# A change to a kernel

A Trainium2 kernel in Tile. Each change is traced through the code before it is run; then its result is given, and at the end why.

## The inputs

From the reference program:

~~~python
D_MODEL = 1024
BATCH = 1
SEQ = 2048
DEPTH = 1
SWA_HEAD_DIM = 64
SWA_HEADS = (D_MODEL // 2) // SWA_HEAD_DIM
SWA_WIDTH = SWA_HEADS * SWA_HEAD_DIM
SWA_PATTERNS = ((128, 1), (512, 4), (2048, 16))
SWA_ROT_DIM = SWA_HEAD_DIM // 4
MLA_NOPE_DIM = 128
MLA_ROPE_DIM = 64
MLA_V_DIM = 128
MLA_QK_DIM = MLA_NOPE_DIM + MLA_ROPE_DIM
MLA_HEADS = (D_MODEL // 2) // MLA_V_DIM
MLA_WIDTH = MLA_HEADS * MLA_V_DIM
MLA_Q_RANK = D_MODEL // 4
MLA_KV_RANK = D_MODEL // 8
Q_BLOCK = 128
MIX_WIDTH = SWA_WIDTH + MLA_WIDTH
IN_SPLITS = (SWA_WIDTH, 2 * SWA_WIDTH, 3 * SWA_WIDTH,
             3 * SWA_WIDTH + MLA_Q_RANK,
             3 * SWA_WIDTH + MLA_Q_RANK + MLA_KV_RANK)
IN_WIDTH = 3 * SWA_WIDTH + MLA_Q_RANK + MLA_KV_RANK + MLA_ROPE_DIM
D_FF = 2816
CONV_WIDTH = 3
ROPE_THETA = 500000.0
LN_EPS = 1e-5
RMS_EPS = 1e-6
NEG_INF = -1e30
DEEPNORM_ALPHA = (2.0 * DEPTH) ** 0.25
DEEPNORM_BETA = (8.0 * DEPTH) ** -0.25
~~~

The reference program's inputs, by name, type and shape:

~~~text
x: float32 [1, 2048, 1024]
positions: int32 [1, 2048]
ln_emb_g: float32 [1024]
ln_emb_b: float32 [1024]
w_in: float32 [1, 1024, 1984]
q_norm_g: float32 [1, 256]
w_uq: float32 [1, 256, 768]
kv_norm_g: float32 [1, 128]
w_ukv: float32 [1, 128, 1024]
out_norm_g: float32 [1, 1024]
w_o: float32 [1, 1024, 1024]
ln1_g: float32 [1, 1024]
ln1_b: float32 [1, 1024]
w_up: float32 [1, 1024, 5632]
conv_w: float32 [1, 3, 5632]
conv_b: float32 [1, 5632]
w_down: float32 [1, 2816, 1024]
ln2_g: float32 [1, 1024]
ln2_b: float32 [1, 1024]
~~~

## The kernel

This version passes the check below. Parts that the changes do not touch are left out, as marked.

~~~python
import math
from contextlib import ExitStack
import numpy as np
import concourse.bass as bass
import concourse.tile as tile
from concourse import mybir
from concourse.masks import make_identity
from concourse._compat import with_exitstack
F32 = mybir.dt.float32
F32R = mybir.dt.float32r
I32 = mybir.dt.int32
AF = mybir.ActivationFunctionType
ALU = mybir.AluOpType
AX = mybir.AxisListType
PSUM = bass.MemoryType.PSUM
DRAM = bass.MemoryType.DRAM
P = 128
S = 2048
D = 1024
NT = S // P
SWA_H = 8
MLA_H = 4
# ... lines 23 to 43 left out
def split(eng, hi, lo, src):
    eng.tensor_scalar(hi, src, 1.0, 0.0, ALU.mult, ALU.add)
    eng.tensor_tensor(lo, src, hi.bitcast(F32), ALU.subtract)
def mm3(nc, out, a, b, start, stop):
    nc.tensor.matmul(out, a[0], b[0], start=start, stop=False)
    nc.tensor.matmul(out, a[0], b[1], start=False, stop=False)
    nc.tensor.matmul(out, a[1], b[0], start=False, stop=stop)
def rope_tables(tc, g, positions, pool, psum):
# ... lines 52 to 54 left out
    with tc.tile_pool(name="rt", bufs=1, reuse_waits="tile") as rt:
# ... lines 56 to 80 left out
        nc.scalar.activation(s2, ang, AF.Sin, scale=0.5)
        nc.scalar.activation(s4, ang, AF.Sin, scale=0.25)
# ... lines 83 to 99 left out
def phase_in(tc, g):
# ... lines 101 to 103 left out
    with ExitStack() as ctx:
        wp = ctx.enter_context(tc.tile_pool(name="in_w", bufs=1, reuse_waits="tile"))
        st = ctx.enter_context(tc.tile_pool(name="in_st", bufs=2, reuse_waits="tile"))
        xp = ctx.enter_context(tc.tile_pool(name="in_x", bufs=2, reuse_waits="tile"))
        xt = ctx.enter_context(tc.tile_pool(name="in_xt", bufs=3, reuse_waits="tile"))
        pt = ctx.enter_context(tc.tile_pool(name="in_pt", bufs=3, space=PSUM, reuse_waits="tile"))
        rope_tables(tc, g, g.positions, g.tab, pt)
        with tc.tile_pool(name="in_z", bufs=1, reuse_waits="tile") as zp:
# ... lines 112 to 115 left out
        op = ctx.enter_context(tc.tile_pool(name="in_o", bufs=2, reuse_waits="tile"))
        sm = ctx.enter_context(tc.tile_pool(name="in_sm", bufs=3, reuse_waits="tile"))
        pm = ctx.enter_context(tc.tile_pool(name="in_pm", bufs=5, space=PSUM, reuse_waits="tile"))
# ... lines 119 to 125 left out
        def load_w(j, part):
            raw = st.tile([P, 2, 512], F32, name="raw")
            ks = slice(2 * part, 2 * part + 2)
# ... lines 129 to 134 left out
        def norm(T, xs):
# ... lines 136 to 147 left out
            hi = xt.tile([P, 8, P], F32R, name="xhi")
            lo = xt.tile([P, 8, P], F32R, name="xlo")
            for b in range(2):
                ps = pt.tile([P, 512], F32, name="ptr")
                for k in range(4):
                    nc.tensor.transpose(ps[:, P * k:P * k + P], xs[:, 512 * b + P * k:512 * b + P * k + P], g.ident)
                h = hi[:, 4 * b:4 * b + 4, :].rearrange("p k c -> p (k c)")
                l = lo[:, 4 * b:4 * b + 4, :].rearrange("p k c -> p (k c)")
                nc.scalar.copy(h, ps)
                nc.vector.tensor_tensor(l, ps, h.bitcast(F32), ALU.subtract)
            return hi, lo
        def product(T, j, xT):
            w = GW[j]
            ps = pm.tile([P, 512], F32, name="pmm")
# ... lines 162 to 165 left out
            if j < 2:
                qk = op.tile([P, 8, 2, 64], F32, name="qk", bufs=3)
                pv = ps.rearrange("p (n d) -> p n d", n=8)
                for t in range(2):
                    nc.scalar.copy(qk[:, :, t, 16:64], pv[:, :, 16:64])
                nc.scalar.copy(qk[:, :, 0, 0:16], pv[:, :, 0:16])
                v = qk[:, :, 0, 0:16]
                rope(nc.vector, sm, [v, qk[:, :, 1, 0:16]], v, g.cos[:, T, ::4], g.sin[:, T, ::4], 8, 8, "rq")
                nc.sync.dma_start(g.qkd[j, P * T:P * T + P], qk.rearrange("p n t d -> p (n t d)"))
            elif j == 2:
                v = op.tile([P, 8, 2, 64], F32R, name="vv")
                pv = ps.rearrange("p (n d) -> p n d", n=8)
                nc.scalar.copy(v[:, :, 0, :], pv)
                nc.vector.tensor_tensor(v[:, :, 1, :], pv, v[:, :, 0, :].bitcast(F32), ALU.subtract)
                nc.sync.dma_start(g.vd[256 + P * T:256 + P * T + P, :], v.rearrange("p n t d -> p (n t d)").bitcast(F32))
            else:
                c = op.tile([P, 512], F32, name="cc")
                junk = op.tile([P, 256], F32, name="junk", bufs=1)
# ... lines 184 to 186 left out
                nc.vector.tensor_scalar(ss[:, 1:2], ss[:, 1:2], 2.0, 0.0, ALU.mult, ALU.add)
                r = rstd(nc, sm, ss, RMS_EPS, 1.0 / 256, 2, "cr")
                nc.vector.tensor_scalar(c[:, 0:256], ps[:, 0:256], r[:, 0:1], 0.0, ALU.mult, ALU.add)
                nc.vector.tensor_scalar(c[:, 256:384], ps[:, 256:384], r[:, 1:2], 0.0, ALU.mult, ALU.add)
                nc.scalar.copy(c[:, 384:448], ps[:, 384:448])
                v = c[:, 384:448].unsqueeze(1)
                rope(nc.gpsimd, sm, [v, c[:, 448:512].unsqueeze(1)], v, g.cos[:, T], g.sin[:, T], 1, 32, "rk")
                nc.sync.dma_start(g.cd[T], c)
        xs = [load_x(0), load_x(1)]
        for part in range(4):
            load_w(0, part)
        nc.scalar.dma_start(gb, g.ln_emb_g.unsqueeze(0).to_broadcast([P, D]))
        nc.scalar.dma_start(bb, g.ln_emb_b.unsqueeze(0).to_broadcast([P, D]))
        W = 3
        xT = {T: norm(T, xs[T] if T < 2 else load_x(T)) for T in range(W)}
        for j in range(4):
            if j:
                for part in range(4):
                    load_w(j, part)
            for T in range(W):
                product(T, j, xT[T])
        for T in range(W, NT):
# ... lines 209 to 262 stand in the diff
                    mm3(nc, ps[:, :256].rearrange("p (h c) -> p h c", h=4),
# ... lines 264 to 310 stand in the diff
    op = pool("o", 2)
# ... lines 312 to 340 stand in the diff
        nc.vector.reduce_max(nb, mx, axis=AX.X)
        nc.vector.tensor_scalar(nb, nb, -scale, 0.0, ALU.mult, ALU.add)
# ... lines 343 to 349 stand in the diff
                for i in range(2):
                    o = 256 * t + P * i
                    kt = 2 * c + t
                    nc.tensor.transpose(ps[:, o:o + P], parts[i][0][kt // 8][:, P * (kt % 8):P * (kt % 8) + P], g.ident)
            hi = pth.tile([P, 512], F32R, name="pt_hi")
            lo = pth.tile([P, 512], F32R, name="pt_lo")
            nc.scalar.copy(hi, ps)
# ... lines 357 to 371 stand in the diff
            nc.vector.tensor_tensor(r, den[:, 0:1], den[:, 1:2], ALU.add)
            nc.vector.reciprocal(r, r)
            nc.vector.tensor_scalar(o[:, i, :], ps[:, P * i:P * i + P], r, 0.0, ALU.mult, ALU.add)
        nc.sync.dma_start(g.od[blk:blk + 2, :, 512 + P * h:512 + P * h + P].rearrange("b p c -> p b c"), o)
    pend = None
# ... lines 377 to 398 stand in the diff
    for name, n, base in (("mid", 256, -64), ("all", P, 0)):
        m = pool.tile([P, n], F32, name=f"mask_{name}")
        nc.gpsimd.memset(m, 0.0)
        for sign in (1, -1):
            nc.gpsimd.affine_select(m, m, pattern=[[sign, n]], base=64 + sign * base, channel_multiplier=-sign,
                                    compare_op=ALU.is_ge, fill=NEG)
        masks[name] = m
    for c, name in enumerate(("first", "last")):
        e = pool.tile([P, 256], F32, name=f"mask_{name}")
        nc.gpsimd.tensor_copy(e, masks["mid"])
        nc.gpsimd.memset(e[:, 192 * c:192 * c + 64], NEG)
        masks[name] = e
    return masks
def swa(tc, g, ctx, ps_s, ps_t, ps_o):
    nc = tc.nc
    scale = 64 ** -0.5
    if True:
        def pool(name, bufs, **kw):
            return ctx.enter_context(tc.tile_pool(name="sw_" + name, bufs=bufs, reuse_waits="tile", **kw))
        cp = pool("c", 1)
        masks = swa_masks(tc, cp)
# ... lines 420 to 422 left out
        wp = pool("w", 2)
        op = pool("o", 1)
        st = pool("st", 2)
        def prep(h):
            qs = [sp.tile([P, S], F32R, name=n) for n in ("qhh", "qll")]
            ks = sp.tile([P, S + 512], F32R, name="kst")
            for a in (0, 256 + S):
                nc.gpsimd.memset(ks[:, a:a + 256].bitcast(F32), 0.0)
            for j in range(2):
                for c in range(4):
                    raw = lp.tile([P, 4, P], F32, name="raw")
                    nc.sync.dma_start(raw, g.qkd[j, 512 * c:512 * c + 512, P * h:P * h + P].rearrange("(T p) c -> p T c", p=P))
                    ps = ps_t.tile([P, 512], F32, name="pst")
                    for i in range(4):
                        nc.tensor.transpose(ps[:, P * i:P * i + P], raw[:, i, :], g.ident)
                    if j == 0:
                        hi, lo = [q[:, 512 * c:512 * c + 512] for q in qs]
                        nc.scalar.copy(hi, ps)
                        nc.vector.tensor_tensor(lo, ps, hi.bitcast(F32), ALU.subtract)
                    else:
# ... lines 443 to 448 stand in the diff
            v = vp.tile([P, 20, P], F32R, name="v")
            vf = v.bitcast(F32)
            if pat == 1:
                nc.sync.dma_start(vf[:, :17], g.vd[192:192 + 17 * P, cs].rearrange("(c p) d -> p c d", p=P))
            elif pat == 2:
                vv = g.vd[:, cs].rearrange("(c p q) d -> q p c d", p=P, q=4)
                for q in range(4):
                    nc.sync.dma_start(vf[:, 5 * q:5 * q + 5], vv[q])
            else:
                nc.sync.dma_start(vf[:, :16], g.vd[256:256 + S, cs].rearrange("(p r) d -> p r d", p=P))
            return v
        def operands(pat, gi, blk, qs, ks):
            if pat == 1:
                b = 4 * gi + blk
                side = "first" if b == 0 else "last" if b == 15 else "mid"
                return [q[:, P * b:P * b + P] for q in qs], ks[:, 192 + P * b:448 + P * b], side
            if pat == 2:
                side = "first" if blk == 0 else "last" if blk == 3 else "mid"
                o = 512 * blk + gi
                return [q[:, o:o + 509:4] for q in qs], ks[:, o:o + 1021:4], side
            r = 4 * gi + blk
            return [q[:, r::16] for q in qs], ks[:, 256 + r:256 + S:16], "all"
        def scores(pat, gi, qs, ks, mx, den):
            n = 256 if pat < 3 else P
            per = 512 // n
            sc = wp.tile([P, 4, 256], F32, name="sc")
            p = sc
            for bank in range(4 // per):
                ps = ps_s.tile([P, per, n], F32, name="pss")
                for i in range(per):
                    blk = bank * per + i
                    q, k, side = operands(pat, gi, blk, qs, ks)
                    for t in range(2):
                        nc.tensor.matmul(ps[:, i, :], q[t], k, start=t == 0, stop=t == 1)
                    nc.vector.tensor_tensor_reduce(out=sc[:, blk, :n], in0=ps[:, i, :], in1=masks[side], scale=1.0,
                                                   scalar=-3e38, op0=ALU.add, op1=ALU.max, accum_out=mx[:, blk:blk + 1])
            nb = st.tile([P, 4], F32, name="nb")
            nc.gpsimd.tensor_scalar(nb, mx, -scale, 0.0, ALU.mult, ALU.add)
            for blk in range(4):
                nc.scalar.activation(p[:, blk, :n], sc[:, blk, :n], AF.Exp, bias=nb[:, blk:blk + 1], scale=scale,
                                     accum_out=den[:, blk:blk + 1])
            return p
        def values(pat, gi, p, v, o):
            slots = 8 if pat < 3 else 4
            th = wp.tile([P, 8, P], F32R, name="th")
            tl = wp.tile([P, 8, P], F32R, name="tl")
            for bank in range(slots // 4):
                ps = ps_t.tile([P, 4, P], F32, name="pst")
                for i in range(4):
                    s_ = 4 * bank + i
                    src = p[:, s_ // 2, P * (s_ % 2):P * (s_ % 2) + P] if pat < 3 else p[:, s_, :P]
                    nc.tensor.transpose(ps[:, i, :], src, g.ident)
                hi, lo = th[:, 4 * bank:4 * bank + 4, :], tl[:, 4 * bank:4 * bank + 4, :]
                nc.scalar.copy(hi, ps)
                nc.vector.tensor_tensor(lo, ps, hi.bitcast(F32), ALU.subtract)
            po = ps_o.tile([P, 4, P], F32, name="pso")
            if pat == 3:
                for r in range(4):
                    for n, t in enumerate((th, tl)):
                        nc.tensor.matmul(po[:, r, :], v[:, 4 * gi + r, :], t[:, r, :], start=n == 0, stop=n == 1)
                nc.scalar.copy(o.rearrange("p (i r) -> p r i", r=16)[:, 4 * gi:4 * gi + 4, :], po)
                return
            for c in range(5):
                chunk = v[:, (4 if pat == 1 else 5) * gi + c, :]
                a, b = max(2 * c - 1, 0), min(2 * c + 1, 8)
                for n, t in enumerate((th, tl)):
                    nc.tensor.matmul(po[:, max(c - 1, 0):min(c + 1, 4), :], chunk, t[:, a:b, :],
                                     start=(c == 0 and n == 0), stop=(c == 4 and n == 1), skip_group_check=True)
            nc.scalar.copy(o[:, 512 * gi:512 * gi + 512] if pat == 1 else o[:, gi::4], po.rearrange("p b i -> p (b i)"))
        def combine(h, os, stats):
            s3 = st.tile([P, 3, 2, NT], F32, name="s3")
            nc.gpsimd.tensor_copy(s3[:, 0], stats[0])
            nc.sync.dma_start(g.std[h, 0].rearrange("t (b p q) -> p (t b) q", b=4, q=4),
                              stats[1].rearrange("p t (b q) -> p (t b) q", q=4))
            nc.sync.dma_start(g.std[h, 1].rearrange("t (p r) -> p t r", p=P), stats[2])
            rows = st.tile([64, P], F32, name="rows")
            nc.sync.dma_start(rows, g.std[h].rearrange("j t (T p) -> (j t T) p", p=P))
            ps = ps_t.tile([P, 512], F32, name="pst")
            nc.tensor.transpose(ps[:, :64], rows, g.ident[:64, :64])
            nc.vector.tensor_copy(s3[:, 1:3].rearrange("p j t n -> p (j t n)"), ps[:, :64])
            m = st.tile([P, NT], F32, name="cm")
            w = st.tile([P, 3, NT], F32, name="cw")
            d = st.tile([P, 3, NT], F32, name="cd")
            nc.vector.tensor_tensor(m, s3[:, 0, 0], s3[:, 1, 0], ALU.max)
            nc.vector.tensor_tensor(m, m, s3[:, 2, 0], ALU.max)
            nc.vector.tensor_tensor(w, s3[:, :, 0, :], bc(m, 3), ALU.subtract)
            nc.scalar.activation(w, w, AF.Exp, scale=scale)
            nc.vector.tensor_tensor(d, w, s3[:, :, 1, :], ALU.mult)
            nc.vector.tensor_tensor(m, d[:, 0], d[:, 1], ALU.add)
            nc.vector.tensor_tensor(m, m, d[:, 2], ALU.add)
            nc.vector.reciprocal(m, m)
            nc.vector.tensor_tensor(w, w, bc(m, 3), ALU.mult)
            for c in range(4):
                prod = []
                for j in range(3):
                    ps = ps_t.tile([P, 4, P], F32, name="pst")
                    for i in range(4):
                        T = 4 * c + i
                        nc.tensor.transpose(ps[:, i, :], os[j][:, P * T:P * T + P], g.ident)
                    t = st.tile([P, 4, P], F32, name="prod")
                    nc.vector.tensor_tensor(t, ps, w[:, j, 4 * c:4 * c + 4].unsqueeze(2).to_broadcast([P, 4, P]), ALU.mult)
                    if j:
# ... lines 551 to 561 stand in the diff
            for pat in (1, 2, 3):
                v = load_v(h, pat)
                for gi in range(4):
                    cs = slice(gi, None, 4) if pat == 2 else slice(4 * gi, 4 * gi + 4)
                    p = scores(pat, gi, qs, ks, stats[pat - 1][:, 0, cs], stats[pat - 1][:, 1, cs])
                    if pend is not None:
                        values(*pend)
# ... lines 569 to 582 stand in the diff
            i = 0 if lag[0] <= lag[1] else 1
            try:
                next(streams[i])
                done[i] += 1
            except StopIteration:
                streams[i] = None
def phase_out(tc, g):
    nc = tc.nc
    with ExitStack() as ctx:
        def pool(name, bufs, **kw):
            return ctx.enter_context(tc.tile_pool(name="out_" + name, bufs=bufs, reuse_waits="tile", **kw))
        wp = pool("w", 1)
        raws = pool("r", 2)
        xp = pool("x", 3)
        sm = pool("sm", 3)
        pt = pool("pt", 3, space=PSUM)
        pm = pool("pm", 4, space=PSUM)
        w = [wp.tile([P, 8, D], F32R, name=f"wo{i}") for i in range(2)]
        w_v = g.w_o[0].rearrange("(k p) c -> p k c", p=P)
        for k in range(8):
            raw = raws.tile([P, D], F32, name="raw")
            nc.scalar.dma_start(raw, w_v[:, k])
            split(nc.gpsimd, w[0][:, k], w[1][:, k], raw)
        consts = []
        for name, src in (("og", g.out_norm_g), ("l1g", g.ln1_g), ("l1b", g.ln1_b)):
            t = wp.tile([P, D], F32, name=name)
            nc.scalar.dma_start(t, src.to_broadcast([P, D]))
            consts.append(t)
        og, lg, lb = consts
        for T in range(NT):
            o = xp.tile([P, D], F32, name="o")
            nc.sync.dma_start(o, g.od[T])
            x0 = xp.tile([P, D], F32, name="x0")
            nc.sync.dma_start(x0, g.x0d[T])
            junk = xp.tile([P, 512], F32, name="junk", bufs=1)
# ... lines 618 to 621 left out
            hi = xp.tile([P, 8, P], F32R, name="ohi", bufs=2)
            lo = xp.tile([P, 8, P], F32R, name="olo", bufs=2)
            for i in range(2):
                cs = slice(512 * i, 512 * i + 512)
                nc.vector.scalar_tensor_tensor(o[:, cs], o[:, cs], r[:, i:i + 1], og[:, cs], ALU.mult, ALU.mult)
                ps = pt.tile([P, 512], F32, name="ptr")
                for k in range(4):
                    nc.tensor.transpose(ps[:, P * k:P * k + P], o[:, 512 * i + P * k:512 * i + P * k + P], g.ident)
                h, l = [t[:, 4 * i:4 * i + 4, :].rearrange("p k c -> p (k c)") for t in (hi, lo)]
                nc.scalar.copy(h, ps)
                nc.vector.tensor_tensor(l, ps, h.bitcast(F32), ALU.subtract)
            y = xp.tile([P, D], F32, name="y", bufs=2)
            bn = sm.tile([P, 2, 6], F32, name="bn")
            mv = sm.tile([P, 2], F32, name="mv")
            for j in range(2):
                cs = slice(512 * j, 512 * j + 512)
                ps = pm.tile([P, 512], F32, name="pmm")
                for n, (a, b) in enumerate(((hi, w[0]), (lo, w[0]), (hi, w[1]))):
# ... lines 640 to 651 left out
def ffn(tc, g):
    nc = tc.nc
    NF = D_FF // P
    H = S // 2
    HT = H // P
    with ExitStack() as ctx:
        def pool(name, bufs, **kw):
            return ctx.enter_context(tc.tile_pool(name="ff_" + name, bufs=bufs, reuse_waits="tile", **kw))
        cp = pool("c", 1)
        ap_ = pool("acc", HT)
        yp = pool("y", 3)
        wp = pool("w", 2)
# ... lines 664 to 679 left out
        def up(f):
            raw = wp.tile([P, 8, P], F32, name="raw")
# ... lines 682 to 685 left out
            pss = [pu.tile([P, 512], F32, name="pu") for _ in range(3)]
# ... lines 687 to 699 left out
        def hidden(f):
# ... lines 701 to 704 left out
            hi = yp.tile([P, H], F32R, name="yhi")
            lo = yp.tile([P, H], F32R, name="ylo")
# ... lines 707 to 709 left out
        def w_down(f):
            raw = dp.tile([P, D], F32, name="draw", bufs=1)
# ... lines 712 to 715 left out
        def down(ys, ws, acc):
            for t in range(HT):
                ts_ = slice(P * t, P * t + P)
                pss = [pd.tile([P, 512], F32, name="pd") for _ in range(2)]
# ... lines 720 to 727 left out
        def finish(half, acc):
            mv = sm.tile([P, HT, 2], F32, name="mv")
            bn = sm.tile([P, 2, 6], F32, name="bn")
            for t in range(HT):
                for j in range(2):
                    nc.vector.bn_stats(bn[:, j, :], acc[t][:, 512 * j:512 * j + 512])
                nc.vector.bn_aggr(mv[:, t, :], bn)
            r = rstd(nc, sm, mv[:, :, 1], LN_EPS, 1.0, HT, "ln2")
            nmr = sm.tile([P, HT], F32, name="nmr")
            nc.vector.scalar_tensor_tensor(nmr, mv[:, :, 0], -1.0, r, ALU.mult, ALU.mult)
            for t in range(HT):
                nc.vector.tensor_scalar(acc[t], acc[t], r[:, t:t + 1], nmr[:, t:t + 1], ALU.mult, ALU.add)
                nc.vector.tensor_tensor(acc[t], acc[t], lg, ALU.mult)
                nc.gpsimd.tensor_tensor(acc[t], acc[t], lb, ALU.add)
                a = H * half + P * t
                nc.sync.dma_start(g.out[0, a:a + P, :], acc[t])
        for half in range(2):
            acc = [ap_.tile([P, D], F32, name="acc") for _ in range(HT)]
            halo = sm.tile([1, D], F32, name="halo", bufs=1)
            nc.sync.dma_start(halo, g.x1d[H - half:H - half + 1, :])
            for t in range(HT):
                nc.sync.dma_start(acc[t], g.x1d[H * half + P * t:H * half + P * t + P, :])
            edge, zero = (H + 1, 0) if half == 0 else (0, H + 1)
            ph = pu.tile([P, 512], F32, name="pu")
            for k in range(8):
                nc.tensor.transpose(ph[:, k:k + 1], halo[:, P * k:P * k + P], g.ident[:1, :1])
# ... lines 754 to 757 left out
            nc.vector.tensor_tensor(l, ph[:, 0:8], h.bitcast(F32), ALU.subtract)
            for t in range(HT):
                for b in range(2):
                    ps = pu.tile([P, 512], F32, name="pu")
                    for k in range(4):
                        nc.tensor.transpose(ps[:, P * k:P * k + P], acc[t][:, 512 * b + P * k:512 * b + P * k + P], g.ident)
                    h, l = [x[:, 4 * b:4 * b + 4, 1 + P * t:1 + P * t + P] for x in xT]
                    pv = ps.rearrange("p (k c) -> p k c", k=4)
                    nc.scalar.copy(h, pv)
                    nc.vector.tensor_tensor(l, pv, h.bitcast(F32), ALU.subtract)
                nc.gpsimd.tensor_scalar(acc[t], acc[t], ALPHA, 0.0, ALU.mult, ALU.add)
            pend = None
            for f in range(0, NF, 2):
                ys = [hidden(f), hidden(f + 1)]
                ws = [w_down(f), w_down(f + 1)]
                if pend is not None:
                    down(*pend, acc)
                pend = (ys, ws)
            down(*pend, acc)
            finish(half, acc)
@with_exitstack
def tile_hybrid_layer(ctx, tc, x, positions, ln_emb_g, ln_emb_b, w_in, q_norm_g, w_uq, kv_norm_g, w_ukv,
                      out_norm_g, w_o, ln1_g, ln1_b, w_up, conv_w, conv_b, w_down, ln2_g, ln2_b, out,
                      stop=None, taps=None):
    nc = tc.nc
    g = Ctx()
    for k, v in list(locals().items()):
        if k not in ("g", "ctx", "tc", "nc"):
            setattr(g, k, v)
    dr = ctx.enter_context(tc.tile_pool(name="dram", bufs=1, space=DRAM))
    g.x0d = dr.tile([NT, P, D], F32, name="x0d")
    g.qkd = dr.tile([2, S, 1024], F32, name="qkd")
    g.vd = dr.tile([S + 512, 1024], F32, name="vd")
# ... lines 791 to 800 stand in the diff
    make_identity(nc, g.ident)
    def tap():
        if taps:
            for name, ap in taps.items():
                src = eval(name, dict(g=g))
# ... lines 806 to 816 stand in the diff
    phase_out(tc, g)
    if stop == "out":
        return tap()
    ffn(tc, g)
    tap()
_INS = ["x", "positions", "ln_emb_g", "ln_emb_b", "w_in", "q_norm_g", "w_uq", "kv_norm_g", "w_ukv", "out_norm_g",
        "w_o", "ln1_g", "ln1_b", "w_up", "conv_w", "conv_b", "w_down", "ln2_g", "ln2_b"]
def kernel(**inputs):
    import concourse.bacc as _bacc
    import concourse.tile as _tile
    from concourse.bass_utils import run_bass_kernel_spmd as _run
    nc = _bacc.Bacc("TRN2", target_bir_lowering=False, num_devices=1)
    arrays, args = {}, []
    for name in _INS:
        a = np.ascontiguousarray(inputs[name])
        arrays[f"in_{name}"] = a
        args.append(nc.dram_tensor(f"in_{name}", a.shape, mybir.dt.from_np(a.dtype), kind="ExternalInput").ap())
    out = nc.dram_tensor("out_0", (1, S, D), F32, kind="ExternalOutput").ap()
# ... lines 835 to 838 left out
~~~

## The check

Each version is built for the chip and then run in the instruction-level simulator with its race detector on. The run must end, and the outputs must be finite and agree with the reference within bounds. A version can fail by a data race, a semaphore race, a deadlock, NaN or inf, wrong values, a read of memory that it has not written, or a refusal by the build. The simulator fills memory that was never written with NaN and refuses most reads of bytes that still belong to an earlier tile. Tile gives a tile its slot at its first write; tiles of one tag take their slots in the order in which the code first writes them, while other ready work may be reordered; a deadlock over slots is found when the kernel is built.

## Change 1, to the kernel above

~~~diff
--- before.py
+++ after.py
@@ -209,54 +209,65 @@
             t = norm(T, load_x(T))
             for j in range(4):
                 product(T, j, t)
-def mla_prologue(tc, g):
+def mla_prologue(tc, g, ps_t, ps_s):
     nc = tc.nc
     with ExitStack() as ctx:
         def pool(name, bufs, **kw):
-            return ctx.enter_context(tc.tile_pool(name="mp_" + name, bufs=bufs, reuse_waits="tile", **kw))
+            return ctx.enter_context(tc.tile_pool(name="mp_" + name, bufs=bufs, side="right", reuse_waits="tile", **kw))
         wp = pool("w", 1)
         op = pool("o", 2)
-        pt = pool("pt", 4, space=PSUM)
-        pm = pool("pm", 4, space=PSUM)
-        ct = [wp.tile([P, 4, 512], F32, name=f"ct{G}") for G in range(4)]
-        for G in range(4):
-            nc.sync.dma_start(ct[G], g.cd[4 * G:4 * G + 4].rearrange("T p c -> p T c"))
         raw = wp.tile([P, 2, 768], F32, name="uq_raw")
-        nc.scalar.dma_start(raw, g.w_uq[0].rearrange("(k p) c -> p k c", p=P))
+        nc.sync.dma_start(raw, g.w_uq[0].rearrange("(k p) c -> p k c", p=P))
         uq = (wp.tile([P, 2, 768], F32R, name="uq_hi"), wp.tile([P, 2, 768], F32R, name="uq_lo"))
         split(nc.gpsimd, uq[0], uq[1], raw)
         raw2 = wp.tile([P, 1024], F32, name="ukv_raw")
-        nc.scalar.dma_start(raw2, g.w_ukv[0])
+        nc.sync.dma_start(raw2, g.w_ukv[0])
         ukv = (wp.tile([P, 1024], F32R, name="ukv_hi"), wp.tile([P, 1024], F32R, name="ukv_lo"))
         split(nc.gpsimd, ukv[0], ukv[1], raw2)
         gq = wp.tile([P, 3], F32, name="gq")
-        nc.scalar.dma_start(gq[:, 0:2], g.q_norm_g[0].rearrange("(k p) -> p k", p=P))
-        nc.scalar.dma_start(gq[:, 2:3], g.kv_norm_g[0].rearrange("(k p) -> p k", p=P))
-        def evac(hi, lo, ps):
-            nc.scalar.copy(hi, ps)
-            nc.vector.tensor_tensor(lo, ps, hi.bitcast(F32), ALU.subtract)
+        nc.sync.dma_start(gq[:, 0:2], g.q_norm_g[0].rearrange("(k p) -> p k", p=P))
+        nc.sync.dma_start(gq[:, 2:3], g.kv_norm_g[0].rearrange("(k p) -> p k", p=P))
         for G in range(4):
             cs = slice(512 * G, 512 * G + 512)
-            cq = [op.tile([P, 2, 512], F32R, name=f"cq{i}") for i in range(2)]
-            ckv = [op.tile([P, 512], F32R, name=f"ckv{i}") for i in range(2)]
-            for k in range(4):
-                ps = pt.tile([P, 512], F32, name="ct_ps")
+            ct = [op.tile([P, 2, 512], F32, name="ct", bufs=3) for _ in range(2)]
+            for i in range(2):
+                nc.sync.dma_start(ct[i], g.cd[4 * G + 2 * i:4 * G + 2 * i + 2].rearrange("T p c -> p T c"))
+            cq = [op.tile([P, 2, 512], F32R, name=f"cq{i}", bufs=1) for i in range(2)]
+            ckv = [op.tile([P, 512], F32R, name=f"ckv{i}", bufs=1) for i in range(2)]
+            for k in (2, 3, 0, 1):
+                ps = ps_t.tile([P, 512], F32, name="pst")
                 for t in range(4):
-                    nc.tensor.transpose(ps[:, P * t:P * t + P], ct[G][:, t, P * k:P * k + P], g.ident)
+                    nc.tensor.transpose(ps[:, P * t:P * t + P], ct[t // 2][:, t % 2, P * k:P * k + P], g.ident)
                 if k < 3:
                     hi, lo = [(cq[i][:, k, :] if k < 2 else ckv[i]) for i in range(2)]
                     nc.scalar.activation(hi, ps, AF.Copy, scale=gq[:, k:k + 1])
                     nc.vector.scalar_tensor_tensor(lo, ps, gq[:, k:k + 1], hi.bitcast(F32), ALU.mult, ALU.subtract)
                 else:
-                    kr = [op.tile([P, 512], F32R, name=f"kr{i}") for i in range(2)]
-                    evac(kr[0], kr[1], ps)
-                    for i in range(2):
-                        nc.sync.dma_start(g.krd[i, :, cs], kr[i].bitcast(F32))
-            qo = [op.tile([P, 2, 3, 256], F32R, name=f"qo{h}", bufs=1) for h in range(MLA_H)]
+                    kr = op.tile([P, 512], F32, name="kr", bufs=1)
+                    nc.vector.tensor_copy(kr, ps)
+                    nc.sync.dma_start(g.krd[:, cs], kr)
+                yield
+            for h in range(MLA_H):
+                ps = ps_s.tile([P, 512], F32, name="pss")
+                mm3(nc, ps, [u[:, 256 * h:256 * h + P] for u in ukv], ckv, True, True)
+                kn = op.tile([P, 512], F32, name="kn")
+                nc.scalar.copy(kn, ps)
+                nc.sync.dma_start(g.knd[h, :, cs], kn)
+            yield
+            vo = op.tile([P, 4, 4, P], F32, name="vo", bufs=1)
+            for t in range(4):
+                ts_ = slice(P * t, P * t + P)
+                ps = ps_s.tile([P, 4, P], F32, name="pss")
+                mm3(nc, ps, [c[:, ts_] for c in ckv],
+                    [u.rearrange("p (h c) -> p h c", h=4)[:, :, P:256] for u in ukv], True, True)
+                nc.vector.tensor_copy(vo[:, :, t, :], ps)
+            nc.sync.dma_start(g.vmd[:, :, 512 * G:512 * G + 512].rearrange("h p c -> p h c"),
+                              vo.rearrange("p h t d -> p h (t d)"))
+            yield
             qr = []
             for t in range(4):
                 T = 4 * G + t
-                ps = pm.tile([P, 512], F32, name="qp_ps")
+                ps = ps_s.tile([P, 512], F32, name="pss")
                 ts_ = slice(P * t, P * t + P)
                 for k in range(2):
                     b = [u[:, k, :].rearrange("p (h c) -> p h c", h=4)[:, :, 128:192] for u in uq]
@@ -264,47 +275,35 @@
                         [c[:, k, ts_] for c in cq], b, k == 0, k == 1)
                 qs = op.tile([P, 4, 64], F32, name="qs")
                 nc.scalar.copy(qs.rearrange("p h c -> p (h c)"), ps[:, :256])
-                qd = op.tile([P, 4, 2, 64], F32, name=f"qd{t}")
+                qd = op.tile([P, 4, 2, 64], F32, name=f"qd{t}", bufs=1)
                 rope(nc.gpsimd, op, [qd[:, :, 0, :], qd[:, :, 1, :]], qs, g.cos[:, T], g.sin[:, T], 4, 32, "rqp")
                 qr.append(qd)
+                if t % 2:
+                    yield
             for h in range(MLA_H):
-                ps = pm.tile([P, 512], F32, name="qp_ps")
-                mm3(nc, ps, [u[:, 256 * h:256 * h + P] for u in ukv], ckv, True, True)
-                kn = [op.tile([P, 512], F32R, name=f"kn{i}") for i in range(2)]
-                evac(kn[0], kn[1], ps)
-                for i in range(2):
-                    nc.sync.dma_start(g.knd[h, i, :, cs], kn[i].bitcast(F32))
-            vo = [op.tile([P, 4, 4, P], F32R, name=f"vo{i}", bufs=1) for i in range(2)]
-            for t in range(4):
-                ts_ = slice(P * t, P * t + P)
-                ps = pm.tile([P, 4, P], F32, name="qp_ps")
-                mm3(nc, ps, [c[:, ts_] for c in ckv],
-                    [u.rearrange("p (h c) -> p h c", h=4)[:, :, P:256] for u in ukv], True, True)
-                evac(vo[0][:, :, t, :], vo[1][:, :, t, :], ps)
-            for i in range(2):
-                nc.sync.dma_start(g.vmd[:, i, :, 512 * G:512 * G + 512].rearrange("h p c -> p h c"),
-                                  vo[i].rearrange("p h t d -> p h (t d)").bitcast(F32))
-            for h in range(MLA_H):
-                ps = pm.tile([P, 512], F32, name="qp_ps")
+                qo = op.tile([P, 2, 2, 256], F32, name="qo")
+                ps = ps_s.tile([P, 512], F32, name="pss")
                 for k in range(2):
                     mm3(nc, ps, [u[:, k, 192 * h:192 * h + P] for u in uq], [c[:, k, :] for c in cq], k == 0, k == 1)
-                pv = ps.rearrange("p (b c) -> p b c", b=2)
-                evac(qo[h][:, :, 0, :], qo[h][:, :, 1, :], pv)
-                ps = pt.tile([P, 512], F32, name="ct_ps")
+                nc.scalar.copy(qo[:, :, 0, :], ps.rearrange("p (b c) -> p b c", b=2))
+                ps = ps_t.tile([P, 512], F32, name="pst")
                 for t in range(4):
                     nc.tensor.transpose(ps[:, P * t:P * t + P], qr[t][:, h].rearrange("p a c -> p (a c)"), g.ident)
-                pv = ps.rearrange("p (b c) -> p b c", b=2)
-                nc.scalar.copy(qo[h][:, :, 2, :], pv)
-                nc.vector.tensor_tensor(qo[h][64:128, :, 2, :], pv[64:128], qo[h][64:128, :, 2, :].bitcast(F32), ALU.subtract)
-                for i in range(2):
-                    nc.sync.dma_start(g.qd[h, 2 * G + i], qo[h][:, i].rearrange("p a c -> p (a c)").bitcast(F32))
-def mla_core(tc, g, ctx, ps_s, ps_t, ps_o):
+                nc.vector.tensor_copy(qo[:, :, 1, :], ps.rearrange("p (b c) -> p b c", b=2))
+                nc.sync.dma_start(g.qd[h, 2 * G:2 * G + 2].rearrange("b p c -> p b c"), qo.rearrange("p b a c -> p b (a c)"))
+                yield
+def mla_core(tc, g, ps_s, ps_t, ps_o):
     nc = tc.nc
     scale = (128 + 64) ** -0.5
+    with ExitStack() as ctx:
+        yield from _mla_core(tc, g, ctx, ps_s, ps_t, ps_o, scale)
+def _mla_core(tc, g, ctx, ps_s, ps_t, ps_o, scale):
+    nc = tc.nc
     def pool(name, bufs):
-        return ctx.enter_context(tc.tile_pool(name="mc_" + name, bufs=bufs, reuse_waits="tile"))
+        return ctx.enter_context(tc.tile_pool(name="mc_" + name, bufs=bufs, side="right", reuse_waits="tile"))
     cp = pool("c", 1)
     kp = pool("k", 1)
+    rp = pool("r", 2)
     qp = pool("q", 2)
     pp = pool("p", 6)
     pth = pool("pt", 3)
@@ -312,29 +311,37 @@
     sm = pool("sm", 6)
     zero = cp.tile([P, 1], F32, name="zero1")
     nc.gpsimd.memset(zero, 0.0)
-    kst = [cp.tile([P, S], F32R, name=f"kst{i}") for i in range(2)]
-    for i in range(2):
-        nc.sync.dma_start(kst[i].bitcast(F32), g.krd[i])
+    def load_split(names, pool_, src):
+        raw = rp.tile([P, 512], F32, name="raw")
+        nc.sync.dma_start(raw, src)
+        t = [pool_.tile([P, 512], F32R, name=n) for n in names]
+        split(nc.gpsimd, t[0], t[1], raw)
+        return t
+    kst = [load_split((f"ksh{c}", f"ksl{c}"), cp, g.krd[:, 512 * c:512 * c + 512]) for c in range(4)]
     def kv(h):
-        kn = [kp.tile([P, S], F32R, name=f"kn{i}") for i in range(2)]
-        v = [kp.tile([P, NT, P], F32R, name=f"v{i}") for i in range(2)]
-        for i in range(2):
-            nc.sync.dma_start(kn[i].bitcast(F32), g.knd[h, i])
-        for i in range(2):
-            nc.sync.dma_start(v[i].rearrange("p t d -> p (t d)").bitcast(F32), g.vmd[h, i])
+        kn = [load_split((f"knh{c}", f"knl{c}"), kp, g.knd[h, :, 512 * c:512 * c + 512]) for c in range(4)]
+        v = [load_split((f"vh{c}", f"vl{c}"), kp, g.vmd[h, :, 512 * c:512 * c + 512]) for c in range(4)]
         return kn, v
+    def load_q(h, pr):
+        q = qp.tile([P, 3, 256], F32R, name="q")
+        raw = rp.tile([P, 512], F32, name="raw")
+        nc.sync.dma_start(raw, g.qd[h, pr])
+        split(nc.gpsimd, q[:, 0, :], q[:, 1, :], raw[:, 0:256])
+        nc.gpsimd.tensor_scalar(q[:, 2, :], raw[:, 256:512], 1.0, 0.0, ALU.mult, ALU.add)
+        nc.gpsimd.tensor_tensor(q[64:128, 2, :], raw[64:128, 256:512], q[64:128, 2, :].bitcast(F32), ALU.subtract)
+        return q
     def scores(q, b, kn):
         p = [pp.tile([P, 1024], F32, name="p") for _ in range(2)]
         mx = sm.tile([P, 4], F32, name="mx")
         nb = sm.tile([P, 1], F32, name="nb")
         den = sm.tile([P, 2], F32, name="den")
         bs = slice(P * b, P * b + P)
-        passes = ((q[:, 0, bs], kn[0]), (q[:, 0, bs], kn[1]), (q[:, 1, bs], kn[0]),
-                  (q[:, 2, bs], kst[0]), (q[:, 2, bs], kst[1]))
         for c in range(4):
+            passes = ((q[:, 0, bs], kn[c][0]), (q[:, 0, bs], kn[c][1]), (q[:, 1, bs], kn[c][0]),
+                      (q[:, 2, bs], kst[c][0]), (q[:, 2, bs], kst[c][1]))
             ps = ps_s.tile([P, 512], F32, name="pss")
             for n, (a, k) in enumerate(passes):
-                nc.tensor.matmul(ps, a, k[:, 512 * c:512 * c + 512], start=n == 0, stop=n == 4)
+                nc.tensor.matmul(ps, a, k, start=n == 0, stop=n == 4)
             nc.vector.tensor_tensor_reduce(out=p[c // 2][:, 512 * (c % 2):512 * (c % 2) + 512], in0=ps,
                                            in1=zero.to_broadcast([P, 512]), scale=1.0, scalar=-3e38,
                                            op0=ALU.add, op1=ALU.max, accum_out=mx[:, c:c + 1])
@@ -343,7 +350,7 @@
         for i in range(2):
             nc.scalar.activation(p[i], p[i], AF.Exp, bias=nb, scale=scale, accum_out=den[:, i:i + 1])
         return p, den
-    def values(blk, parts, v, po, cs):
+    def values(parts, v, po, cs):
         for c in cs:
             ps = ps_t.tile([P, 512], F32, name="pst")
             for t in range(2):
@@ -357,15 +364,15 @@
             nc.vector.tensor_tensor(lo, ps, hi.bitcast(F32), ALU.subtract)
             for t in range(2):
                 kt = 2 * c + t
-                mm3(nc, po[:, :256], [a[:, kt, :] for a in v], [a[:, 256 * t:256 * t + 256] for a in (hi, lo)],
-                    kt == 0, kt == NT - 1)
+                vs = [a[:, P * (kt % 4):P * (kt % 4) + P] for a in v[kt // 4]]
+                mm3(nc, po[:, :256], vs, [a[:, 256 * t:256 * t + 256] for a in (hi, lo)], kt == 0, kt == NT - 1)
     def finish(h, blk, parts, po):
         ot = op.tile([P, 256], F32, name="ot", bufs=1)
         nc.scalar.copy(ot, po[:, :256])
         ps = ps_t.tile([P, 512], F32, name="pst")
         for i in range(2):
             nc.tensor.transpose(ps[:, P * i:P * i + P], ot[:, P * i:P * i + P], g.ident)
-        o = op.tile([P, 2, P], F32, name="ob")
+        o = op.tile([P, 2, P], F32, name="ob", bufs=1)
         for i in range(2):
             den = parts[i][1]
             r = sm.tile([P, 1], F32, name="rden")
@@ -377,22 +384,22 @@
     for h in range(MLA_H):
         kn, v = kv(h)
         for pr in range(8):
-            q = qp.tile([P, 3, 256], F32R, name="q")
-            nc.sync.dma_start(q.rearrange("p a c -> p (a c)").bitcast(F32), g.qd[h, pr])
+            q = load_q(h, pr)
             parts = []
             for i in range(2):
                 parts.append(scores(q, i, kn))
+                yield
                 if pend is not None:
                     if i == 0:
                         po = ps_o.tile([P, 512], F32, name="pso")
-                    values(pend[1], pend[2], pend[3], po, range(4 * i, 4 * i + 4))
+                    values(pend[2], pend[3], po, range(4 * i, 4 * i + 4))
                     if i == 1:
-                        finish(pend[0], pend[1], pend[2], po)
-                yield
+                        finish(*pend[:3], po)
+                    yield
             pend = (h, 2 * pr, parts, v)
     po = ps_o.tile([P, 512], F32, name="pso")
-    values(pend[1], pend[2], pend[3], po, range(8))
-    finish(pend[0], pend[1], pend[2], po)
+    values(pend[2], pend[3], po, range(8))
+    finish(*pend[:3], po)
 def swa_masks(tc, pool):
     nc = tc.nc
     masks = {}
@@ -443,6 +450,7 @@
                         k = ks[:, 256 + 512 * c:768 + 512 * c]
                         nc.scalar.copy(k, ps)
                         nc.vector.tensor_tensor(k[64:128], ps[64:128], k[64:128].bitcast(F32), ALU.subtract)
+                    yield
             return qs, ks
         def load_v(h, pat):
             cs = slice(P * h, P * h + P)
@@ -551,11 +559,12 @@
                         nc.gpsimd.tensor_tensor(prod, prod, t, ALU.add)
                     else:
                         prod = t
-                acc = st.tile([P, 4, 64], F32, name="acc")
+                acc = st.tile([P, 4, 64], F32, name="acc", bufs=1)
                 nc.gpsimd.tensor_tensor(acc, prod[:, :, 0:64], prod[:, :, 64:128], ALU.add)
                 nc.sync.dma_start(g.od[4 * c:4 * c + 4, :, 64 * h:64 * h + 64].rearrange("T p c -> p T c"), acc)
+                yield
         for h in range(SWA_H):
-            qs, ks = prep(h)
+            qs, ks = yield from prep(h)
             os = [op.tile([P, S], F32, name=f"o{j}") for j in range(3)]
             stats = [st.tile([P, 2, NT], F32, name=f"stat{j}") for j in range(3)]
             pend = None
@@ -569,14 +578,17 @@
                     pend = (pat, gi, p, v, os[pat - 1])
                     yield
             values(*pend)
-            combine(h, os, stats)
+            yield from combine(h, os, stats)
 def attention(tc, g):
-    nc = tc.nc
     with ExitStack() as ctx:
         ps = [ctx.enter_context(tc.tile_pool(name=f"at_p{n}", bufs=b, space=PSUM, reuse_waits="tile"))
               for n, b in (("s", 3), ("t", 3), ("o", 2))]
-        streams = [swa(tc, g, ctx, *ps), mla_core(tc, g, ctx, *ps)]
-        total = [12 * SWA_H, 16 * MLA_H]
+        def mla():
+            yield from mla_prologue(tc, g, ps[1], ps[0])
+            g.tab_stack.close()
+            yield from mla_core(tc, g, *ps)
+        streams = [swa(tc, g, ctx, *ps), mla()]
+        total = [(12 + 8 + 4) * SWA_H, 4 * 12 + 4 * 8 * MLA_H]
         done = [0, 0]
         while streams[0] or streams[1]:
             lag = [done[i] / total[i] if streams[i] else 2.0 for i in range(2)]
@@ -791,10 +803,10 @@
     g.x1d = dr.tile([S, D], F32, name="x1d")
     g.std = dr.tile([SWA_H, 2, 2, S], F32, name="std")
     g.cd = dr.tile([NT, P, 512], F32, name="cd")
-    g.qd = dr.tile([MLA_H, 8, P, 768], F32, name="qd")
-    g.knd = dr.tile([MLA_H, 2, P, S], F32, name="knd")
-    g.vmd = dr.tile([MLA_H, 2, P, S], F32, name="vmd")
-    g.krd = dr.tile([2, P, S], F32, name="krd")
+    g.qd = dr.tile([MLA_H, 8, P, 512], F32, name="qd")
+    g.knd = dr.tile([MLA_H, P, S], F32, name="knd")
+    g.vmd = dr.tile([MLA_H, P, S], F32, name="vmd")
+    g.krd = dr.tile([P, S], F32, name="krd")
     g.od = dr.tile([NT, P, 1024], F32, name="od")
     const = ctx.enter_context(tc.tile_pool(name="const", bufs=1))
     g.ident = const.tile([P, P], F32, name="ident")
@@ -806,11 +818,12 @@
                 if src.dtype == F32R:
                     src = src.bitcast(F32)
                 nc.sync.dma_start(ap, src)
-    with tc.tile_pool(name="tab", bufs=1, reuse_waits="tile") as g.tab:
-        phase_in(tc, g)
-        if stop == "in":
-            return tap()
-        mla_prologue(tc, g)
+    g.tab_stack = ExitStack()
+    g.tab = g.tab_stack.enter_context(tc.tile_pool(name="tab", bufs=1, side="right", reuse_waits="tile"))
+    phase_in(tc, g)
+    if stop == "in":
+        g.tab_stack.close()
+        return tap()
     attention(tc, g)
     if stop == "attn":
         return tap()
~~~

### Trace

1. The diff, hunk by hunk.
 - `mla_prologue`: becomes a generator; pools move to `side="right"`; PSUM tiles come from the shared `ps_t` (tag `pst`) and `ps_s` (tag `pss`); `ct` has 3 slots; `kr`, `kn`, `vo` and `qo` become plain F32.
 - `mla_core`/`_mla_core`: own ExitStack, right side, new pool `rp` (tag `raw`, 2 slots), `load_split`, `load_q`, chunked `kst`/`kn`/`v`.
 - `scores` and `values` index chunks; `ob` drops to 1 slot; the main loop yields after each `scores` and after each `values`.
 - `swa`: yields in `prep` and `combine`; `acc` drops to 1 slot.
 - `attention`: second stream is prologue, then `g.tab_stack.close()`, then core; totals become 192 and 176.
 - DRAM shapes: `qd` 512 wide, `knd`, `vmd`, `krd` lose the hi/lo index. `tab` moves to an ExitStack on the right.

2. Prologue data. Do `cq` and `ckv` with one slot get overwritten early? G=1 first writes `ckv` at k=2, after G=0's kn and vo products read it. Those readers are earlier in the code and depend on nothing from G=1, so the release arrives. `ct` takes slots 1,2 at G=0, then the third and a freed one at G=1. Closes.

3. Values. `kr` holds both 64-row copies from `cd` columns 384:512. `load_q` writes `q[:, 2, :]` rounded, then replaces rows 64 to 127 by raw minus rounded, giving [hi; lo] against `kst` hi and lo: the former three-part product. All operands of that gpsimd subtraction start at partition 64 and lie in SBUF; the Trainium skill (PSUM) bars GpSimd only from PSUM, and `split` here reads `raw` in SBUF. Chunk indices agree: kt=9 gives `v[2]`, columns 128 to 255. DRAM shapes match: `qo` is [P,2,2,256], so 512 per block. Closes.

4. Pool nesting. On the right: `tab`, then `mp_`, closed when the prologue generator ends, then `tab`, then `mc_`. That is last in, first out; swa pools stay on the default side. Total SBUF cannot be formed, since several pools are in left-out lines.

5. Slots across yields. `po` holds one of two `pso` slots while swa writes several `pso` tiles. Does swa need the held slot? Slots come from the free pool, so swa reuses the other one after each copy. Closes.

6. Head change in `mla_core`. `pend = (h, 2 * pr, parts, v)` carries head 0's `v` into head 1, while `kn, v = kv(h)` allocates `vh0..3`, `vl0..3` again in `kp` with one slot each. Question: can the new `v` wait for the old one without stopping something the old one needs?
 The `raw` tiles in code order are: kn chunks 0 to 3, v chunks 0 to 3, then `load_q`'s raw. There are two slots.
 The kn raws clear once head 0's scores are finished. Raw v0 and v1 fill both slots; their splits need old `vh0`, `vh1`, whose readers are c=0..3. Those belong to `values(..., range(0, 4))`, emitted at i=0.
 After that, raw v2 and v3 fill both slots. Their splits need old `vh2`, `vh3`, read by kt=8..15, which is c=4..7, in the i=1 call.
 The q raw is the ninth tile and needs a slot from v2 or v3. So head 1's first `q` needs head 0's last `values(range(4, 8))`.

7. Does that `values` call need head 1's q? By data it does not: it reads old `parts`, old `v` and `po`. Taken alone, reordering could run it first. But it writes `pst`, and head 1's `scores` writes `pss`, and both tags are shared with swa. The swa steps in between must be placed.

8. Step counts. Swa per head: `prep` 8 yields, 12 loop yields, 4 in `combine`: 24. MLA: prologue 4 × 12 = 48; head 0 gives 2 + 7×4 = 30. So 78 steps precede the head change.
 Swa runs while done0/192 <= done1/176, so with done1=m it reaches floor(12m/11)+1.
 - m=78: swa done is 86. MLA step 79: `kv(1)`, `load_q`, `scores(q, 0, kn)`.
 - m=79: 87, so swa step 87 runs. MLA step 80: values c=0..3.
 - m=80: 88, so swa step 88 runs. MLA step 81: `scores(q, 1, kn)`.
 - m=81: 89, so swa step 89 runs. MLA step 82: values c=4..7.
 Steps 87, 88 and 89 are steps 15, 16 and 17 of swa head 3, that is loop trips 6, 7 and 8 (counting from 0): pat 2 gi 2, pat 2 gi 3, pat 3 gi 0.

9. Tag order at that place.
 - `pss`: MLA `scores` (needs head 1's q), then swa trip 6, then swa trip 7.
 - `pst`: swa trip 6's `values` of trip 5; MLA c=0..3; swa trip 7's `values(*pend)` of trip 6; swa trip 8's; MLA c=4..7.
 Swa `values` of trip 6 transposes the `p` made by `scores` of trip 6, whose `pss` tile may not be first written before MLA's `pss` tiles.

10. Following the chain: q raw waits for the v2 (or v3) raw slot; that split waits for old `vh2`/`vl2` (or chunk 3); their release waits for MLA c=4..7; the `pst` tiles of those wait in tag order for swa's `pst` of trip 6; that waits for swa `pss` of trip 6; that waits for MLA's first `pss` of head 1; that waits for q. The chain returns to its start. Reordering other ready work cannot break it, since every link is a data dependency, a slot or same-tag order. MLA c=0..3 may still run, as it stands ahead of the blocked `pst`, but it frees only chunks 0 and 1.

11. The removed form: head 1's `q` came by DMA straight into its own `q` slot, with no staging tag shared with `v`. Thus q did not wait for the old `v`, and the cycle enters with `rp`.

12. Remaining places. `acc` and `ob` with one slot wait only for their own DMA out. `rows`, `s3` and `prod` keep their order. `stop == "in"` closes `tab` before the tap. All three close.

13. Forecast: one certain fault, the slot cycle through `raw`, `vh2`/`vh3`, `pst` and `pss` at the change from MLA head 0 to head 1. It follows from fixed step counts, so it should be met while the kernel is built, before any value is compared.

Verdict before the run: it deadlocks (chance of passing: 4 in 100).

### Result

The version deadlocked.

~~~text
DeadlockException: Deadlock detected!
Tile kst_9823 (needed by I-9824, InstMemset from kernel.py::437) is waiting for a slot of tag 'kst' (without tag= or offset=, a tile's tag is its name) of pool 'sw_s' (bufs=1); all of that tag's slots are held by kst_7820.
Tile raw_9956 (needed by I-9957, InstDMACopy from kernel.py::441) is waiting for a slot of tag 'raw' (without tag= or offset=, a tile's tag is its name) of pool 'sw_l' (bufs=2); all of that tag's slots are held by raw_9826, raw_9872.
Tile v_10338 (needed by I-10339, InstDMACopy from kernel.py::460) is waiting for a slot of tag 'v' (without tag= or offset=, a tile's tag is its name) of pool 'sw_v' (bufs=2); all of that tag's slots are held by v_8647, v_9113.
Tile raw_8874 (needed by I-8875, InstDMACopy from kernel.py::328) is waiting for a slot of tag 'raw' (without tag= or offset=, a tile's tag is its name) of pool 'mc_r' (bufs=2); all of that tag's slots are held by raw_8861, raw_8867.
Tile vh2_8863 (needed by I-8865, InstTensorScalarPtr from kernel.py::45) is waiting for a slot of tag 'vh2' (without tag= or offset=, a tile's tag is its name) of pool 'mc_k' (bufs=1); all of that tag's slots are held by vh2_6144.
Tile vh3_8869 (needed by I-8871, InstTensorScalarPtr from kernel.py::45) is waiting for a slot of tag 'vh3' (without tag= or offset=, a tile's tag is its name) of pool 'mc_k' (bufs=1); all of that tag's slots are held by vh3_6150.
If the tiles on a line above must be live at the same time, raise bufs= for their tag or give some of them another tag.
  line 848, in kernel: with _tile.TileContext(nc) as tc:
~~~

## Trying a fix

Step 10 found this: `raw_8874` is head 1's first q raw, `raw_8861` and `raw_8867` stage v chunks 2 and 3, and `vh2_8863`, `vh3_8869` wait for `vh2_6144`, `vh3_6150`. The repair must load v after head 0's last `values`; a separate q tag would cost space.

~~~diff
--- before.py
+++ after.py
@@ -319,8 +319,8 @@
         return t
     kst = [load_split((f"ksh{c}", f"ksl{c}"), cp, g.krd[:, 512 * c:512 * c + 512]) for c in range(4)]
-    def kv(h):
-        kn = [load_split((f"knh{c}", f"knl{c}"), kp, g.knd[h, :, 512 * c:512 * c + 512]) for c in range(4)]
-        v = [load_split((f"vh{c}", f"vl{c}"), kp, g.vmd[h, :, 512 * c:512 * c + 512]) for c in range(4)]
-        return kn, v
+    def load_kn(h):
+        return [load_split((f"knh{c}", f"knl{c}"), kp, g.knd[h, :, 512 * c:512 * c + 512]) for c in range(4)]
+    def load_v(h):
+        return [load_split((f"vh{c}", f"vl{c}"), kp, g.vmd[h, :, 512 * c:512 * c + 512]) for c in range(4)]
     def load_q(h, pr):
         q = qp.tile([P, 3, 256], F32R, name="q")
@@ -383,5 +383,5 @@
     pend = None
     for h in range(MLA_H):
-        kn, v = kv(h)
+        kn = load_kn(h)
         for pr in range(8):
             q = load_q(h, pr)
@@ -397,4 +397,6 @@
                         finish(*pend[:3], po)
                     yield
+            if pr == 0:
+                v = load_v(h)
             pend = (h, 2 * pr, parts, v)
     po = ps_o.tile([P, 512], F32, name="pso")
~~~

The new head's v tiles now follow both old `values` calls in the code, so their slots depend only on earlier work; the head's first q no longer queues behind them. The first reader of the new v comes at `pr` 1. Yields, tags and space stay as they were, and six `p` slots still suffice. What remains is a fault that the build's early stop hid, such as a race or an error in the new layouts. Chance of passing: 86 in 100.

The patched version passed the check.

The run confirms that the patch cures the fault: v's replacement now follows the old v's readers at each head change, though nothing was run on a chip. "The repair must load v after head 0's last `values`" is too strong, since the try itself names a separate q tag. Given up is staging the next head's v before that head's first pair. The run does not show the PSUM links.

## Why change 1 failed

A slot comes free only after its tile's last reader, and tiles of one tag are first written in code order. So a tile queued behind a blocked one in a shared tag must not be needed by the blocked tile's release. The first half is how Tile frees a slot, the second comes from the checker's description, and the cycle comes from the code. Before the change, q and v came by DMA into tags of their own, so neither could hold up the other.

On a chip. The build stops while the instructions are being ordered, so no program exists and nothing reaches a chip.

The trace in hindsight. The forecast was right, by the true cause. Step 6 decided it, and steps 8 to 10 supplied the link through `pst` and `pss`; their counts hold when recounted. The message confirms the slot half, and the absence of `vh0` and `vh1` fits step 10's remark that c=0..3 can still run. It names no PSUM tag, so that half rests on the code. Step 3 miscounts when it calls the rotary product three-part: both halves of q against both halves of `kst` give all four partial products, as they did before the change. Step 4's space total rested on left-out lines; the patched version, which keeps the same tiles, passes the same check and settles it.

To carry over. When a change stages several loads through one small shared tag and a software pipeline still holds the previous head's operands, check that no reader of the old tile needs anything queued behind its replacement, whether directly or through tags shared with an interleaved stream.
